# HGRN chunk scores computed query-major, masked in one predicated copy, then transposed back on TensorE

A Trainium2 kernel in Tile, reviewed for correctness before it was run.

## The reference

~~~python
import math
import jax, jax.numpy as jnp
from jax import lax
import numpy as np
D_MODEL = 1024
BATCH = 1
SEQ = 1024
DEPTH = 1
N_META = 16
SSM_WIDTH = 1024
SSM_GROUP = 16
SSM_GROUPS = SSM_WIDTH // SSM_GROUP
SSM_STATE = 64
DT_MIN = 1e-3
DT_MAX = 1e-1
HGRN_WIDTH = 1024
HGRN_HEAD_DIM = 128
HGRN_HEADS = HGRN_WIDTH // HGRN_HEAD_DIM
HGRN_CHUNK = 16
D_FF = 2816
CONV_WIDTH = 3
EPS = 1e-6
IN_COLS = SSM_WIDTH + 4 * HGRN_WIDTH + 2 * D_MODEL
kernel_name = 'hybrid_s5_hgrn2_gated_merge_block'
def rmsnorm(x, g):
    xf = x.astype(jnp.float32)
    y = xf * lax.rsqrt(jnp.mean(xf * xf, axis=-1, keepdims=True) + EPS)
    return (y * g.astype(jnp.float32)).astype(x.dtype)
def _complex_affine_combine(e1, e2):
    a1r, a1i, b1r, b1i = e1
    a2r, a2i, b2r, b2i = e2
    ar = a1r * a2r - a1i * a2i
    ai = a1r * a2i + a1i * a2r
    br = a2r * b1r - a2i * b1i + b2r
    bi = a2r * b1i + a2i * b1r + b2i
    return ar, ai, br, bi
def s5_mixer(u, lam_re, lam_im, log_dt, b_re, b_im, c_re, c_im, d_skip, w_glu):
    bsz, L, _ = u.shape
    uf = u.astype(jnp.float32).reshape(bsz, L, SSM_GROUPS, SSM_GROUP)
    lr = lam_re.astype(jnp.float32)
    li = lam_im.astype(jnp.float32)
    dt = jnp.exp(log_dt.astype(jnp.float32))[:, None]
    mag = jnp.exp(lr * dt)
    ab_re = mag * jnp.cos(li * dt)
    ab_im = mag * jnp.sin(li * dt)
    den = lr * lr + li * li
    nr = ab_re - 1.0
    coef_re = (nr * lr + ab_im * li) / den
    coef_im = (ab_im * lr - nr * li) / den
    br = b_re.astype(jnp.float32)
    bi = b_im.astype(jnp.float32)
    bb_re = coef_re[..., None] * br - coef_im[..., None] * bi
    bb_im = coef_re[..., None] * bi + coef_im[..., None] * br
    v_re = jnp.einsum('blgh,gph->blgp', uf, bb_re)
    v_im = jnp.einsum('blgh,gph->blgp', uf, bb_im)
    a_re = jnp.broadcast_to(ab_re[None, None], (1, L, SSM_GROUPS, SSM_STATE))
    a_im = jnp.broadcast_to(ab_im[None, None], (1, L, SSM_GROUPS, SSM_STATE))
    _, _, s_re, s_im = lax.associative_scan(_complex_affine_combine, (a_re, a_im, v_re, v_im), axis=1)
    y = (jnp.einsum('blgp,ghp->blgh', s_re, c_re.astype(jnp.float32))
         - jnp.einsum('blgp,ghp->blgh', s_im, c_im.astype(jnp.float32))
         + d_skip.astype(jnp.float32).reshape(SSM_GROUPS, SSM_GROUP) * uf)
    y = jax.nn.gelu(y.reshape(bsz, L, SSM_WIDTH)).astype(u.dtype)
    return y * jax.nn.sigmoid(y @ w_glu)
def hgrn2_mixer(q, f_logit, i_in, og, lb, norm_g):
    bsz, L, _ = q.shape
    n_chunks = L // HGRN_CHUNK
    def heads(t):
        return t.reshape(bsz, n_chunks, HGRN_CHUNK, HGRN_HEADS, HGRN_HEAD_DIM).transpose(1, 0, 3, 2, 4)
    lbf = lb.astype(jnp.float32)
    f = lbf + (1.0 - lbf) * jax.nn.sigmoid(f_logit.astype(jnp.float32))
    log_f = jnp.log(f)
    qh = heads(q.astype(jnp.float32))
    kh = heads(1.0 - f)
    vh = heads(i_in.astype(jnp.float32))
    cum = jnp.cumsum(heads(log_f), axis=3)
    q_in = qh * jnp.exp(cum)
    k_in = kh * jnp.exp(-cum)
    k_out = kh * jnp.exp(cum[..., -1:, :] - cum)
    chunk_decay = jnp.exp(cum[..., -1, :])
    causal = jnp.tril(jnp.ones((HGRN_CHUNK, HGRN_CHUNK), dtype=bool))
    def chunk_step(state, xs):
        qi, ki, ko, v, dec = xs
        scores = jnp.where(causal, jnp.einsum('bhtd,bhsd->bhts', qi, ki), 0.0)
        o = jnp.einsum('bhts,bhsv->bhtv', scores, v) + jnp.einsum('bhtd,bhdv->bhtv', qi, state)
        state = dec[..., None] * state + jnp.einsum('bhsd,bhsv->bhdv', ko, v)
        return state, o
    init = jnp.zeros((bsz, HGRN_HEADS, HGRN_HEAD_DIM, HGRN_HEAD_DIM), jnp.float32)
    _, o = lax.scan(chunk_step, init, (q_in, k_in, k_out, vh, chunk_decay))
    o = o.transpose(1, 0, 3, 2, 4).reshape(bsz, L, HGRN_HEADS, HGRN_HEAD_DIM)
    o = o * lax.rsqrt(jnp.mean(o * o, axis=-1, keepdims=True) + EPS) * norm_g.astype(jnp.float32)
    o = o.reshape(bsz, L, HGRN_WIDTH).astype(q.dtype)
    return o * jax.nn.silu(og)
def causal_dwconv(u, w, b):
    L = u.shape[1]
    up = jnp.pad(u, ((0, 0), (CONV_WIDTH - 1, 0), (0, 0)))
    out = b
    for j in range(CONV_WIDTH):
        out = out + up[:, j:j + L, :] * w[j]
    return out
def setup_inputs(seed: int = 0) -> dict:
    key = jax.random.key(seed)
    ks = jax.random.split(key, 24)
    f32 = jnp.float32
    def nrm(k, shape, scale):
        return jax.random.normal(k, shape, f32) * scale
    n_idx = jnp.arange(SSM_STATE, dtype=f32)
    return {
        'x': nrm(ks[0], (BATCH, SEQ, D_MODEL), 1.0),
        'meta_tokens': nrm(ks[1], (N_META, D_MODEL), 1.0),
        'mix_norm_g': 1.0 + nrm(ks[2], (DEPTH, D_MODEL), 0.02),
        'w_in': nrm(ks[3], (DEPTH, D_MODEL, IN_COLS), D_MODEL ** -0.5),
        'ssm_lambda_re': -0.5 + nrm(ks[4], (DEPTH, SSM_GROUPS, SSM_STATE), 0.01),
        'ssm_lambda_im': math.pi * n_idx + nrm(ks[5], (DEPTH, SSM_GROUPS, SSM_STATE), 0.01),
        'ssm_log_dt': jax.random.uniform(ks[6], (DEPTH, SSM_GROUPS), f32, math.log(DT_MIN), math.log(DT_MAX)),
        'ssm_b_re': nrm(ks[7], (DEPTH, SSM_GROUPS, SSM_STATE, SSM_GROUP), (2 * SSM_GROUP) ** -0.5),
        'ssm_b_im': nrm(ks[8], (DEPTH, SSM_GROUPS, SSM_STATE, SSM_GROUP), (2 * SSM_GROUP) ** -0.5),
        'ssm_c_re': nrm(ks[9], (DEPTH, SSM_GROUPS, SSM_GROUP, SSM_STATE), SSM_STATE ** -0.5),
        'ssm_c_im': nrm(ks[10], (DEPTH, SSM_GROUPS, SSM_GROUP, SSM_STATE), SSM_STATE ** -0.5),
        'ssm_d': nrm(ks[11], (DEPTH, SSM_WIDTH), 1.0),
        'ssm_w_glu': nrm(ks[12], (DEPTH, SSM_WIDTH, SSM_WIDTH), SSM_WIDTH ** -0.5),
        'w_ssm_proj': nrm(ks[13], (DEPTH, SSM_WIDTH, D_MODEL), SSM_WIDTH ** -0.5),
        'hgrn_lb_logits': nrm(ks[14], (DEPTH + 1, HGRN_WIDTH), 0.1),
        'hgrn_norm_g': 1.0 + nrm(ks[15], (DEPTH, HGRN_HEAD_DIM), 0.02),
        'w_hgrn_proj': nrm(ks[16], (DEPTH, HGRN_WIDTH, D_MODEL), HGRN_WIDTH ** -0.5),
        'w_out': nrm(ks[17], (DEPTH, D_MODEL, D_MODEL), D_MODEL ** -0.5),
        'ffn_norm_g': 1.0 + nrm(ks[18], (DEPTH, D_MODEL), 0.02),
        'w_up': nrm(ks[19], (DEPTH, D_MODEL, 2 * D_FF), D_MODEL ** -0.5),
        'conv_w': nrm(ks[20], (DEPTH, CONV_WIDTH, 2 * D_FF), CONV_WIDTH ** -0.5),
        'conv_b': nrm(ks[21], (DEPTH, 2 * D_FF), 0.01),
        'w_down': nrm(ks[22], (DEPTH, D_FF, D_MODEL), D_FF ** -0.5),
        'final_norm_g': 1.0 + nrm(ks[23], (D_MODEL,), 0.02),
    }
def reference(x, meta_tokens, mix_norm_g, w_in, ssm_lambda_re, ssm_lambda_im, ssm_log_dt,
              ssm_b_re, ssm_b_im, ssm_c_re, ssm_c_im, ssm_d, ssm_w_glu, w_ssm_proj,
              hgrn_lb_logits, hgrn_norm_g, w_hgrn_proj, w_out, ffn_norm_g, w_up, conv_w,
              conv_b, w_down, final_norm_g):
    bsz = x.shape[0]
    meta = jnp.broadcast_to(meta_tokens.astype(x.dtype)[None], (bsz, N_META, D_MODEL))
    h = jnp.concatenate([meta, x], axis=1)
    lower_bounds = jnp.cumsum(jax.nn.softmax(hgrn_lb_logits.astype(jnp.float32), axis=0), axis=0)
    o1 = SSM_WIDTH
    o2 = o1 + HGRN_WIDTH
    o3 = o2 + HGRN_WIDTH
    o4 = o3 + HGRN_WIDTH
    o5 = o4 + HGRN_WIDTH
    o6 = o5 + D_MODEL
    for l in range(DEPTH):
        z = rmsnorm(h, mix_norm_g[l])
        p = z @ w_in[l]
        y_a = s5_mixer(p[..., :o1], ssm_lambda_re[l], ssm_lambda_im[l], ssm_log_dt[l],
                       ssm_b_re[l], ssm_b_im[l], ssm_c_re[l], ssm_c_im[l], ssm_d[l], ssm_w_glu[l])
        y_b = hgrn2_mixer(p[..., o1:o2], p[..., o2:o3], p[..., o3:o4], p[..., o4:o5],
                          lower_bounds[l], hgrn_norm_g[l])
        merged = (jax.nn.sigmoid(p[..., o5:o6]) * (y_a @ w_ssm_proj[l])
                  + jax.nn.sigmoid(p[..., o6:]) * (y_b @ w_hgrn_proj[l]))
        h = h + merged @ w_out[l]
        z = rmsnorm(h, ffn_norm_g[l])
        u = causal_dwconv(z @ w_up[l], conv_w[l], conv_b[l])
        h = h + (jax.nn.silu(u[..., :D_FF]) * u[..., D_FF:]) @ w_down[l]
    return rmsnorm(h[:, N_META:], final_norm_g)
_drawn_inputs = setup_inputs
def setup_inputs(seed=0):
    import zlib
    import numpy as np
    out = dict(_drawn_inputs(seed))
    spreads = {}
    factors = {'mix_norm_g': 3.572,
     'ssm_lambda_re': 64.0,
     'ssm_lambda_im': 25.256,
     'ssm_log_dt': 25.84,
     'ssm_b_re': 36.152,
     'ssm_b_im': 35.768,
     'ssm_c_re': 35.968,
     'ssm_c_im': 35.872,
     'hgrn_norm_g': 8.0,
     'ffn_norm_g': 12.265,
     'conv_b': 23.195,
     'final_norm_g': 8.447}
    for name, (base, spread) in spreads.items():
        noise = np.random.default_rng([zlib.crc32(name.encode()), seed]).standard_normal(out[name].shape)
        drawn = base * np.exp(spread * noise) if base else spread * noise
        out[name] = __import__('jax').numpy.asarray(drawn.astype(out[name].dtype))
    for name, factor in factors.items():
        out[name] = (out[name] * factor).astype(out[name].dtype)
    return out
~~~

## The kernel before

This version passed the check below.

Parts that the change does not touch are left out, as marked.

~~~python
import math
from contextlib import ExitStack
import concourse.bass as bass
import concourse.tile as tile
from concourse import mybir
from concourse.masks import make_identity
from concourse._compat import with_exitstack
F32 = mybir.dt.float32
F32R = mybir.dt.float32r
I32 = mybir.dt.int32
U8 = mybir.dt.uint8
BF16 = mybir.dt.bfloat16
AF = mybir.ActivationFunctionType
ALU = mybir.AluOpType
MUL, ADD, SUB, MAX, MIN = ALU.mult, ALU.add, ALU.subtract, ALU.max, ALU.min
DRAM = bass.MemoryType.DRAM
PSUM = bass.MemoryType.PSUM
P = 128
D = 1024
NK = D // P
NM = 16
NT = D + NM
T0 = 14
N1 = NT - T0
FF = 2816
NF = FF // P
EPS = 1e-6
TC = 8
NC = NT // TC
NTL = [(0, 344), (344, 344), (688, 352)]
N1L = [(0, 342), (342, 342), (684, 342)]
HB = 528
NPO = (0, 2, 4, 5)
NJ0 = 2
NHH = 12
KN = 640
NGATE = (3, 1, 1, 1, 1, 1, 1, 1, 6)
NWARM = 9
MAGIC = 12582912.0
# ... lines 40 to 49 left out
):
    nc = tc.nc
    WQ = nc.sync
    V, S, G, PE, SY = nc.vector, nc.scalar, nc.gpsimd, nc.tensor, nc.sync
# ... lines 54 to 64 left out
    def scan(o, a, b, init, op0, op1):
        V.tensor_tensor_scan(out=o, data0=a, data1=b, initial=init, op0=op0, op1=op1)
    def bc(ap, ax, shape):
        return ap.unsqueeze(ax).to_broadcast(shape)
    const = ctx.enter_context(tc.tile_pool(name="const", bufs=1))
    wpool = ctx.enter_context(tc.tile_pool(name="wpool", bufs=2))
    psums = [tc.alloc_tile_pool(name="psum1", bufs=1, space=PSUM)]
    dram = ctx.enter_context(tc.tile_pool(name="dram", bufs=1, space=DRAM))
    def cst(shape, name, dt=F32):
        return const.tile(shape, dt, name=name)
    def pj():
        return psums[-1].tile([P, 512], F32, tag="pj", name="pj", bufs=7 if len(psums) == 1 else 3)
    def sm():
        return psums[-1].tile([P, 512], F32, tag="sm", name="sm", bufs=1 if len(psums) == 1 else 5)
    phase1 = ExitStack()
    phase1.enter_context(tc.manual_schedule())
    ident = cst([P, P], "ident")
    make_identity(nc, ident)
    ones1 = cst([P, 1], "ones1")
    G.memset(ones1, 1.0)
# ... lines 85 to 94 left out
    def token_rstd(acc, n, dst, pool):
        nt = (n + P - 1) // P
        last = n - (nt - 1) * P
        ps = sm()
        for i in range(nt):
            m = min(P, n - P * i)
            for j, a in enumerate(acc):
                PE.matmul(
                    ps[:m, i : i + 1], a[:, P * i : P * i + m], ones1, start=(j == 0), stop=(j == len(acc) - 1)
                )
        v, y, t, h = (pool.tile([P, 9], F32, name=f"tr{j}_{n}", tag=f"tr{j}") for j in range(4))
# ... lines 106 to 110 left out
        for b in range(0, n, 512):
            w = min(512, n - b)
            ps = sm()
            for i in range(b // P, (b + w + P - 1) // P):
                m = min(P, n - P * i)
                o = P * i - b
                PE.matmul(
                    ps[:, o : o + m], y[:m, i : i + 1].to_broadcast([m, P]), ident[:m, :m], start=True, stop=True
                )
            S.copy(out=dst[:, b : b + w], in_=ps[:, :w])
            yield
    def step(g, n=1):
        for _ in range(n):
            next(g, None)
    def load_raw(src):
        raw = wpool.tile([P, NK, P], F32, tag="wr", name="wr")
# ... lines 127 to 130 left out
    def split_w(raw):
        hi = wpool.tile([P, NK, P], F32R, tag="wh", name="wh")
        lo = wpool.tile([P, NK, P], F32R, tag="wl", name="wl")
        S.copy(out=hi, in_=raw)
        tt(V, lo, raw, hi.bitcast(F32), SUB)
        return hi, lo
    def proj_tile(hl, ah, al, off, s, l):
# ... lines 138 to 140 left out
        for k in range(NK):
            for w, x in ((hi, ah), (hi, al), (lo, ah)):
                PE.matmul(
                    ps[:, :l], w[:, k, :], x[:, k, off + s : off + s + l], start=(n == 0), stop=(n == 3 * NK - 1)
                )
# ... lines 146 to 155 left out
    slot_a = tc.alloc_tile_pool(name="slot_a", bufs=1, side="right")
    ah = slot_a.tile([P, NK, NT], F32R, name="ah")
    al = slot_a.tile([P, NK, NT], F32R, name="al")
    u_d = [dram.tile([P, TC, NC], F32, name=f"u_d{b}") for b in range(NK)]
    y_d = [dram.tile([P, TC, NC - 1], F32, name=f"y_d{b}") for b in range(NK)]
    yb_d = [dram.tile([P, N1], F32, name=f"yb_d{b}") for b in range(NK)]
    ga_d = [dram.tile([P, N1], F32, name=f"ga_d{b}") for b in range(2 * NK)]
    t_d = [dram.tile([P, 32, NC], F32, name=f"t_d{i}") for i in range(3)]
    ap_d = dram.tile([TC, 2, 64, 64], F32, name="ap_d")
    s5c = tc.alloc_tile_pool(name="s5c", bufs=1)
    XK = s5c.tile([P, 64, 9], F32, name="XK")
    YK = s5c.tile([P, 64, 9], F32, name="YK")
    X2 = s5c.tile([P, 64], F32, name="X2")
    Y2 = s5c.tile([P, 64], F32, name="Y2")
    r8 = s5c.tile([P, 64], F32, name="r8")
    mV = s5c.tile([P, HB], BF16, name="mV")
    mC = s5c.tile([P, HB], BF16, name="mC")
    mE = s5c.tile([P, HB], BF16, name="mE")
    cmask = s5c.tile([P, P], U8, name="cmask")
    lbs = s5c.tile([P, 2, NK], F32, name="lbs")
    c0 = s5c.tile([P, NK], F32, name="c0")
    c1 = s5c.tile([P, NK], F32, name="c1")
    hgh = s5c.tile([P, 1], F32, name="hgh")
    dds = s5c.tile([16, 64], F32, name="dds")
    p1 = tc.alloc_tile_pool(name="p1", bufs=1, side="right")
    p0 = tc.alloc_tile_pool(name="p0", bufs=1)
    accs = [p0.tile([P, NT], F32, name=f"acc{i}") for i in range(2)]
    rstd = p0.tile([P, NT], F32, name="rstd")
    def masks():
        for m, starts in ((mV, [(0, 32)]), (mC, []), (mE, [(31, 32)])):
            G.memset(m, 0.0)
            for a, st in starts:
                G.memset(m[:, 0:512].rearrange("p (a b) -> p a b", b=st)[:, :, a : a + 1], 1.0)
        G.memset(mV[:, 512:513], 1.0)
        G.memset(mV[:, 16:528].rearrange("p (a b) -> p a b", b=128)[:, :, 0:1], 1.0)
        G.memset(mC[:, 0:1], 1.0)
        G.memset(mC[:, 16:528].rearrange("p (a b) -> p a b", b=128)[:, :, 0:1], 1.0)
        G.memset(mE[:, 16:528].rearrange("p (a b) -> p a b", b=128)[:, :, 127:128], 1.0)
        G.memset(mE[:, 15:16], 1.0)
        cmf = p1.tile([P, P], F32, name="cmf")
        G.memset(cmf, 1.0)
        for r in range(4):
            R = slice(32 * r, 32 * r + 32)
            G.affine_select(
                out=cmf[R, 0:32], in_=cmf[R, 0:32], pattern=[[1, 32]], compare_op=ALU.is_ge, fill=0.0, base=0,
                channel_multiplier=-1,
            )
        V.tensor_copy(out=cmask, in_=cmf)
    def small_consts():
        SY.dma_start(lbs, lbl)
        SY.dma_start(hgh, hgn)
        SY.dma_start(dds, dd)
        yield
        ts(V, hgh, hgh, 0.5, MUL)
        df = p1.tile([P, NK], F32, name="lbdf")
        tt(V, df, lbs[:, 0, :], lbs[:, 1, :], SUB)
        act(df, df, AF.Tanh, scale=0.5)
        ts(V, df, df, 0.5, MUL, 0.5, ADD)
        ts(V, c0, df, 0.5, MUL, 0.5, ADD)
        ts(V, c1, df, -0.5, MUL, 0.5, ADD)
    def cmul(e, orr, oi, ar, ai, br, bi, t1, t2):
        tt(e, t1, ar, br, MUL)
        tt(e, t2, ai, bi, MUL)
        tt(e, orr, t1, t2, SUB)
        tt(e, t1, ar, bi, MUL)
        tt(e, t2, ai, br, MUL)
        tt(e, oi, t1, t2, ADD)
    def s5_params():
        W = 160
        def pt(name):
            return p1.tile([P, W], F32, name=name)
        EP = p1.tile([P, 8, 2, 32], F32, name="EP")
        lr, li, dt = pt("lr"), pt("li"), pt("dt")
        SY.dma_start(lr, lre)
        SY.dma_start(li, lim)
        SY.dma_start(dt, ldt)
        yield
        n, r, q = pt("pn"), pt("pr"), pt("pq")
        def exp_(o, x):
            ts(V, x, x, -87.0, MAX, 88.0, MIN)
            ts(V, n, x, LOG2E, MUL, MAGIC, ADD)
            ts(V, n, n, -MAGIC, ADD)
            stt(V, r, n, -LN2H, x, MUL, ADD)
            stt(V, r, n, -LN2L, r, MUL, ADD)
            cs = [1.0 / math.factorial(i) for i in range(8)]
            ts(V, q, r, cs[7], MUL)
# ... lines 242 to 275 left out
        yield
        L2, L1, L3 = slice(0, 64), slice(64, 128), slice(128, 160)
        e = [(cs[:, L3], sn[:, L3])]
        w1, w2 = h2[:, 0:32], h2[:, 32:64]
        for i in range(10):
            c, s = e[-1]
            if i < 2:
                nx = p1.tile([P, 2, 32], F32, name=f"ex{i}")
# ... lines 284 to 302 left out
        pw = p1.tile([P, 2, 9, W], F32, name="pw")
        t1 = p1.tile([P, 4, W], F32, name="pt1")
        t2 = p1.tile([P, 4, W], F32, name="pt2")
# ... lines 306 to 310 left out
        for m in (1, 2, 4):
            br = bc(pw[:, 0, m, :], 1, [P, m, W])
            bi = bc(pw[:, 1, m, :], 1, [P, m, W])
            cmul(
                V, pw[:, 0, m + 1 : 2 * m + 1, :], pw[:, 1, m + 1 : 2 * m + 1, :], pw[:, 0, 1 : m + 1, :],
# ... lines 316 to 334 left out
        LO, HI = slice(0, 64), slice(64, 128)
# ... lines 336 to 348 left out
        apw = p1.tile([64, 2, TC, 64], F32, name="apw")
        t3, t4 = (t[LO].rearrange("p a b -> p (a b)")[:, 0 : TC * 64].rearrange("p (a b) -> p a b", a=TC) for t in (t1, t2))
        cmul(
            V, apw[:, 0], apw[:, 1], pw[LO, 0, 0:TC, L1], pw[LO, 1, 0:TC, L1], bc(cre[LO, L1], 1, [64, TC, 64]),
            bc(cim[LO, L1], 1, [64, TC, 64]), t3, t4,
        )
        for j in range(TC):
            SY.dma_start(ap_d[j].rearrange("r g p -> g r p"), apw[:, :, TC - 1 - j, :])
    def s5_tables(EP, a, e):
        tC = tb.tile([P, 16, NC], F32, name=f"tC{a}")
        tS = tb.tile([P, 16, NC], F32, name=f"tS{a}")
        t1 = tb.tile([P, 16, 32], F32, name=f"t1{a}")
        t2 = tb.tile([P, 16, 32], F32, name=f"t2{a}")
        cols = slice(16 * a, 16 * a + 16)
        e.memset(tC[:, :, 0:1], 1.0)
        e.memset(tS[:, :, 0:1], 0.0)
# ... lines 365 to 387 left out
    uts = [p1.tile([P, TC, NC], F32, tag="ut", name="ut", bufs=3) for _ in range(2)]
# ... lines 389 to 391 left out
    V.memset(accs[1][:, 0:256], 0.0)
    wps = sm()
    for i in range(NWARM):
        PE.matmul(wps, warm[:, 0:P], warm, start=True, stop=True)
    def w3(pool, n):
        return [pool.tile([P, NK, P], d, tag=t, name=t, bufs=n) for t, d in (("wr", F32), ("wh", F32R), ("wl", F32R))]
# ... lines 398 to 401 left out
    xrs = [p0.tile([P, NT], F32, name=f"xr{k}") for k in range(NK)]
    def chunk(w3_, pst, k):
        raw, hi, lo = w3_
        for n, (w, x) in enumerate(((hi, ah), (lo, ah), (hi, al))):
            for ps, (s, l) in zip(pst, NTL):
                PE.matmul(
                    ps[:, :l], w[:, k, :], x[:, k, s : s + l], start=(k == 0 and n == 0), stop=(k == NK - 1 and n == 2)
                )
    def b01(i, k):
        chunk(w01[i], pss[i], k)
    def evac_u(ut, pst):
        for ps, (s, l) in zip(pst, NTL):
            S.copy(out=part(ut, s, l), in_=by_j(ps[:, :l]))
    def split_into(w3_):
        raw, hi, lo = w3_
        S.copy(out=hi, in_=raw)
        tt(V, lo, raw, hi.bitcast(F32), SUB)
    def square(k):
        on_pool = k in (0, 2, 4)
        a = accs[0 if on_pool else 1]
        d = a if k < 2 else p0.tile([P, NT], F32, tag="sq", name="sq", bufs=2)
# ... lines 423 to 432 left out
    for k in range(NK):
        for i, (raw, hi, lo) in enumerate(w01):
            if k % 2 == i:
                c = slice(k - i, k - i + 2)
                WQ.dma_start(raw[:, c, :], wi[i][:, c, :])
        xr = xrs[k]
# ... lines 439 to 444 left out
    for k in range(NK):
        for i, (raw, hi, lo) in enumerate(w01):
            if k % 2 == i:
                c = slice(k - i, k - i + 2)
                S.copy(out=hi[:, c, :], in_=raw[:, c, :])
                tt(V, lo[:, c, :], raw[:, c, :], hi[:, c, :].bitcast(F32), SUB)
        for s, l in x_cols(k):
            e = slice(s, s + l)
            act(ah[:, k, e], xrs[k][:, e], AF.Copy, scale=g1s[:, k : k + 1])
            stt(V, al[:, k, e], xrs[k][:, e], g1s[:, k : k + 1], ah[:, k, e].bitcast(F32), MUL, SUB)
# ... lines 455 to 475 left out
    def renorm(k):
        S.copy(out=ah[:, k, :], in_=xrs[k])
        tt(V, al[:, k, :], xrs[k], ah[:, k, :].bitcast(F32), SUB)
    ps23 = [banks(), banks()]
# ... lines 480 to 492 left out
    for i in (2, 3):
        uts.append(p1.tile([P, TC, NC], F32, tag="ut", name="ut", bufs=3))
# ... lines 495 to 500 left out
    def u_tile(b, ut, s, l):
        S.copy(out=part(ut, s, l), in_=by_j(proj_tile(hl, ah, al, 0, s, l)))
    hpa = tc.alloc_tile_pool(name="hpa", bufs=1, reuse_waits="tile")
    tb = tc.alloc_tile_pool(name="tb", bufs=1, side="right")
    step(consts)
    for b in range(4, NK):
        if b > 4:
            hl = load_w(wi[b])
        ut = p1.tile([P, TC, NC], F32, tag="ut", name="ut", bufs=3)
# ... lines 510 to 516 left out
    def full(h, name):
        return hps[h % 2].tile([P, NT + 1], F32, tag="hf", name=name, bufs=4)
    def half(name):
        return hps[1].tile([P, HB], F32, tag="hh", name=name, bufs=NHH)
    def ev_copy(dst):
        def f(ps, s, l):
            S.copy(out=dst[:, s : s + l], in_=ps)
        return f
    def ev_tanh(dst):
# ... lines 526 to 528 left out
    def hgrn_proj_in(h, st):
        vT, f, q, gt = (full(h, n) for n in ("vT", "f", "q", "gt"))
        st.extend((q, f, vT, gt))
        def ev_silu(ps, s, l):
            th = hpa.tile([P, 342], F32, tag="hs", name="th", bufs=3)
            act(th, ps, AF.Tanh, scale=0.5)
            S.copy(out=gt[:, s : s + l], in_=ps)
            stt(V, gt[:, s : s + l], th, 1.0, gt[:, s : s + l], ADD, MUL)
        yield from proj_steps(wi[24 + h], ah, al, 0, NTL, ev_copy(vT))
# ... lines 538 to 541 left out
        yield from proj_steps(wi[32 + h], ah, al, T0, N1L, ev_silu)
    def chunks(ap):
        return ap.rearrange("p (n b) -> p n b", n=4)
    def o_norm(po, n, m, gt, cols, carry_o0=None):
        ss = hps[1].tile([P, 4], F32, tag="n0", name="ss", bufs=2)
# ... lines 547 to 549 left out
        y, t, hh = (hps[1].tile([P, 4], F32, tag=f"n{j}", name=f"n{j}", bufs=2) for j in (1, 2, 3))
        ts(V, ss[:m, :n], ss[:m, :n], 1.0 / P, MUL, EPS, ADD)
        rsqrt(y[:m, :n], ss[:m, :n], t[:m, :n], hh[:m, :n])
        on = half("on")
        tt(
            V, on[:m, : n * P].rearrange("p (n b) -> p n b", n=n), po[:m, : n * P].rearrange("p (n b) -> p n b", n=n),
            bc(y[:m, :n], 2, [m, n, P]), MUL,
        )
        def fin():
            pb = sm()
            for i in range(n):
                PE.transpose(pb[:, i * m : (i + 1) * m], on[:m, i * P : (i + 1) * P], ident[:m, :m])
            g = gt[:, cols : cols + n * m]
            stt(V, g, pb[:, : n * m], hgh, g, MUL, MUL)
        return fin
    def hgrn_mix(h, hh, carry, q, f, vT, gt):
        if True:
            x0 = 512 * hh
            fx = f[:, x0 : x0 + HB]
            k, Vp, Wp, Cp = half("k"), half("V"), half("W"), half("C")
# ... lines 570 to 573 left out
            vtok = half("vtok")
            pv = sm()
            for n in range(4):
                PE.transpose(pv[:, n * P : (n + 1) * P], vT[:, x0 + 16 + n * P : x0 + 16 + (n + 1) * P], ident)
            S.copy(out=vtok[:, 0:512], in_=pv)
            yield
            q4 = q[:, x0 + 2 : x0 + 514].rearrange("p (a b) -> p a b", b=32)
            V4 = Vp[:, 16:528].rearrange("p (a b) -> p a b", b=32)
            W4 = Wp[:, 16:528].rearrange("p (a b) -> p a b", b=32)
            Rt, Qb, ko = half("R"), half("Qb"), half("ko")
            R4 = Rt[:, 0:512].rearrange("p (a b) -> p a b", b=32)
            Q4 = Qb[:, 0:512].rearrange("p (a b) -> p a b", b=32)
            V.reciprocal(out=R4[:, :, 0:16], in_=W4[:, :, 0:16])
            V.reciprocal(out=R4[:, :, 16:32], in_=V4[:, :, 16:32])
            K6 = Kb[:, 0 : 4 * KN].rearrange("p (n i w) -> p n i w", n=4, w=160)
            def by32(ap):
                return ap.rearrange("p (n i w) -> p n i w", n=4, w=32)
            tt(V, K6[:, :, :, 0:32], by32(k[:, 0:512]), by32(Wp[:, 0:512]), MUL)
            K4 = Kb[:, 16 : 16 + 4 * KN].rearrange("p (n e) -> p n e", n=4)
            V3 = chunks(Vp[:, 16:528])
            for i in (1, 2, 3):
                w = 32 * i - 16
# ... lines 596 to 598 left out
                )
            ko3 = chunks(ko[:, 0:512])
            tt(
                V, ko3[:, :, 0:112], K4[:, :, 384 : 384 + 112], V3[:, :, 127:128].to_broadcast([P, 4, 112]), MUL,
            )
            tt(V, ko3[:, :, 112:128], chunks(k[:, 16:528])[:, :, 112:128], chunks(Wp[:, 16:528])[:, :, 112:128], MUL)
            yield
            tt(V, K6[:, :, :, 32:48], by32(k[:, 16:528])[:, :, :, 16:32], by32(Rt[:, 0:512])[:, :, :, 16:32], MUL)
            tt(V, Q4[:, :, 0:16], q4[:, :, 0:16], R4[:, :, 0:16], MUL)
            tt(V, Q4[:, :, 16:32], q4[:, :, 16:32], V4[:, :, 16:32], MUL)
            pk = sm()
            nn = 4 if hh == 0 else 3
            for n in range(nn):
                PE.transpose(pk[:, n * P : (n + 1) * P], ko[:, n * P : (n + 1) * P], ident)
            kot = half("kot")
            S.copy(out=kot[:, : nn * P], in_=pk[:, : nn * P])
            if hh == 0:
                m0 = hps[1].tile([P, 4], F32, tag="m0", name="m0", bufs=1)
                V.reciprocal(out=m0[:, 0:2], in_=Wp[:, 14:16])
                tt(V, m0[:, 2:4], m0[:, 0:2], q[:, 0:2], MUL)
                p0 = sm()
                PE.transpose(p0[:16, 0:P], vT[:, 0:16], ident)
                PE.transpose(p0[:16, P : 2 * P], Kb[:, 0:16], ident)
                PE.matmul(p0[:16, 2 * P : 2 * P + 2], Kb[:, 0:16], m0[:, 2:4], start=True, stop=True)
                vk0 = hps[1].tile([16, 2 * P], F32, tag="vk0", name="vk0", bufs=1)
                S.copy(out=vk0, in_=p0[:16, 0 : 2 * P])
                s0 = hps[1].tile([16, 2], F32, tag="s0", name="s0", bufs=1)
                tt(V, s0, p0[:16, 2 * P : 2 * P + 2], m16, MUL)
                po0 = sm()
                PE.matmul(po0[:, P : 2 * P], vk0[:, P : 2 * P], vk0[:, 0:P], start=True, stop=True)
                PE.matmul(po0[:2, 0:P], s0, vk0[:, 0:P], start=True, stop=True)
            yield
            pp = sm()
            for n in range(nn):
                PE.matmul(
                    pp[:, n * P : (n + 1) * P], kot[:, n * P : (n + 1) * P], vtok[:, n * P : (n + 1) * P], start=True,
                    stop=True,
                )
            St = half("St")
            if hh == 0:
                S.copy(out=St[:, 0:P], in_=po0[:, P : 2 * P])
                o_norm(po0, 1, 2, gt, 0)()
            else:
                V.tensor_copy(out=St[:, 0:P], in_=carry)
            for n in range(nn):
                dst = carry if n == 3 else St[:, (n + 1) * P : (n + 2) * P]
                x = 16 + n * P + 127
                stt(V, dst, St[:, n * P : (n + 1) * P], Cp[:, x : x + 1], pp[:, n * P : (n + 1) * P], MUL, ADD)
            tt(V, Cp[:, 16:528], Cp[:, 16:528], q[:, x0 + 2 : x0 + 514], MUL)
            psc = sm()
            for n in range(4):
                for i in range(4):
                    e = 16 + KN * n + 128 * i
                    m = 32 * (i + 1)
                    PE.matmul(
                        psc[:m, n * P + 32 * i : n * P + 32 * i + 32], Kb[:, e : e + m],
                        Qb[:, n * P + 32 * i : n * P + 32 * i + 32], start=True, stop=True,
                    )
            sT = sTs[hh]
            for r in range(4):
                R = slice(32 * r, 32 * r + 32)
                w = P - 32 * r
                V.copy_predicated(
                    out=sT[R, :, 32 * r : P], mask=bc(cmask[R, 0:w], 1, [32, 4, w]),
                    data=psc[R, :].rearrange("p (n b) -> p n b", n=4)[:, :, 32 * r : P],
                )
            yield
            po = sm()
            for n in range(4):
                c = slice(n * P, (n + 1) * P)
                PE.matmul(po[:, c], sT[:, n, :], vtok[:, c], start=True, stop=False)
                PE.matmul(po[:, c], Cp[:, 16 + n * P : 16 + (n + 1) * P], St[:, c], start=False, stop=True)
            fin = o_norm(po, 4, P, gt, 2 + x0)
            yield
            fin()
        if hh == 1:
            SY.dma_start(yb_d[h], gt[:, 0:N1])
    def s5_half(hb):
        b, gs = hb // 2, hb % 2
        g0 = 8 * b + 4 * gs
        c0_ = 64 * gs
        Ct = sp.tile([P, 4, NC], F32, tag="ct", name="Ct")
        St = sp.tile([P, 4, NC], F32, tag="st", name="St")
        rows = slice(64 * gs, 64 * gs + 64)
        for dst, i, r in ((Ct, 0, 0), (Ct, 0, 64), (St, 1, 0), (St, 2, 64)):
            SY.dma_start(dst[r : r + 64], t_d[i][rows, 4 * b : 4 * b + 4, :])
        U = sp.tile([P, 4, NC], F32, tag="run", name="U", bufs=4)
        for g in range(4):
            SY.dma_start(U[:, g, :], u_d[b][c0_ + 16 * g : c0_ + 16 * g + 16].rearrange("h j c -> j h c"))
        Av = sp.tile([P, 2, 256], F32, tag="pt", name="Av", bufs=3)
        Bv = sp.tile([P, 2, 256], F32, tag="pt", name="Bv", bufs=3)
        for ri in range(2):
            SY.dma_start(
                Av[:, ri, :], ap_d[:, ri, g0 : g0 + 4, :].rearrange("j g p -> j (g p)").unsqueeze(1).to_broadcast([TC, 16, 256])
            )
            SY.dma_start(
                Bv[:, ri, :],
                bj[ri, :, g0 : g0 + 4, :].rearrange("h g p -> h (g p)").unsqueeze(0).to_broadcast([TC, 16, 256]),
            )
        W = sp.tile([P, 4, 2, 64], F32, tag="w", name="W")
        t1 = sp.tile([P, 4, 64], F32, tag="ptmp", name="t1", bufs=2)
        t2 = sp.tile([P, 4, 64], F32, tag="ptmp", name="t2", bufs=2)
        A = [Av[:, ri, :].rearrange("p (g x) -> p g x", g=4) for ri in range(2)]
        B = [Bv[:, ri, :].rearrange("p (g x) -> p g x", g=4) for ri in range(2)]
        cmul(V, W[:, :, 0, :], W[:, :, 1, :], A[0], A[1], B[0], B[1], t1, t2)
        bl = sp.tile([P, 2, 4, 16], F32, tag="bl", name="bl")
        cl = sp.tile([P, 2, 4, 16], F32, tag="cl", name="cl")
        SY.dma_start(bl, bp[:, :, g0 : g0 + 4, :])
        SY.dma_start(cl, cp[:, :, g0 : g0 + 4, :])
        Vk = sp.tile([P, 4, 9, 16], F32, tag="vk", name="Vk")
        vt = sp.tile([P, 4, 9, 16], F32, tag="pt", name="vt", bufs=3)
        gg = slice(g0, g0 + 4)
        sh = [P, 4, 9, 16]
        tt(V, Vk, cl[:, 0].unsqueeze(2).to_broadcast(sh), XK[:, gg, :].unsqueeze(3).to_broadcast(sh), MUL)
# ... lines 713 to 718 left out
        yield
        pk = sm()
        for g in range(4):
            PE.matmul(
                pk[:16, g * P : (g + 1) * P], bl[:, 0, g, :], Vk[:, g, 0:8, :].rearrange("p k h -> p (k h)"), start=True,
                stop=True,
            )
        kt = sp.tile([16, 4, P], F32, tag="pt", name="kt", bufs=3)
        S.copy(out=kt, in_=pk[:16, :].rearrange("p (g x) -> p g x", g=4))
        di = sp.tile([16, 4, 16], F32, tag="di", name="di")
        tt(V, di, bc(ident[:16, :16], 1, [16, 4, 16]), dds[:, g0 : g0 + 4].unsqueeze(2).to_broadcast([16, 4, 16]), MUL)
        tt(V, kt[:, :, 0:16], kt[:, :, 0:16], di, ADD)
        KT = KTs[0]
# ... lines 732 to 734 left out
        w = sp.tile([P, 4, NC], F32, tag="run", name="w", bufs=4)
        for a in range(2):
            pw_ = sm()
            for g in (2 * a, 2 * a + 1):
                PE.matmul(
                    pw_[:, (g - 2 * a) * NC : (g - 2 * a + 1) * NC], W[:, g].rearrange("p r x -> p (r x)"), U[:, g, :],
                    start=True, stop=True,
                )
            S.copy(out=w[:, 2 * a : 2 * a + 2, :], in_=pw_[:, : 2 * NC].rearrange("p (g c) -> p g c", g=2))
        x = sp.tile([P, 4, NC], F32, tag="run", name="x", bufs=4)
        def swap(o, i):
            SY.dma_start(o[0:64], i[64:128])
            SY.dma_start(o[64:128], i[0:64])
        ws = sp.tile([P, 4, NC], F32, tag="run", name="ws", bufs=4)
# ... lines 749 to 756 left out
        yield
        tt(V, w, x, Ct, MUL)
        tt(V, ws, ws, St, MUL)
        tt(V, w, w, ws, SUB)
        yield
        yo = sp.tile([P, 4, NC - 1], F32, tag="yo", name="yo")
        for a in range(2):
            py = sm()
            for g in (2 * a, 2 * a + 1):
                o = py[:, (g - 2 * a) * (NC - 1) : (g - 2 * a + 1) * (NC - 1)]
                PE.matmul(o, KT[:, g, :], U[:, g, 1:NC], start=True, stop=False)
                PE.matmul(
                    o, Vk[:, g, 1:9, :].rearrange("p k h -> p (k h)"), w[:, g, 0 : NC - 1], start=False, stop=True
                )
            act(
                yo[:, 2 * a : 2 * a + 2, :], py[:, : 2 * (NC - 1)].rearrange("p (g c) -> p g c", g=2),
                AF.Gelu_apprx_tanh,
            )
        for g in range(4):
            SY.dma_start(y_d[b][c0_ + 16 * g : c0_ + 16 * g + 16].rearrange("h t c -> t h c"), yo[:, g, :])
    m16 = cst([16, 2], "m16")
    G.memset(m16, 1.0)
    G.affine_select(
        out=m16, in_=m16, pattern=[[1, 2]], compare_op=ALU.is_ge, fill=0.0, base=T0, channel_multiplier=-1
    )
    def ga_steps(m):
        def ev(ps, s, l):
            g = hpa.tile([P, 342], F32, tag="hs", name="ga", bufs=3)
            act(g, ps, AF.Tanh, scale=0.5)
            SY.dma_start(ga_d[m][:, s : s + l], g)
        yield from proj_steps(wi[40 + m], ah, al, T0, N1L, ev)
    gates = iter(range(2 * NK))
    def gate_steps(n):
        for _ in range(n):
            yield from ga_steps(next(gates))
    def main_steps(h, st):
        if h < NK:
            yield from hgrn_proj_in(h, st)
        yield from gate_steps(NGATE[h])
    MIX0 = {0: 1, 1: 1, 2: 1, 3: 1, 5: 1, 6: 1}
    MIX1 = {4: 1, 5: 1, 7: 1, 8: 1, 10: 1, 11: 1}
    S5A = {0: 1, 2: 1, 3: 1, 4: 1, 5: 1, 6: 1}
    S5B = {8: 1, 9: 1, 10: 1, 11: 1, 12: 1, 13: 1}
    prev = []
    for _ in main_steps(0, prev):
        step(params)
        step(tabs[1])
    step(params, 99)
    step(tabs[1], 99)
    tb.release()
    p1.release()
    psums.pop().release()
    psums.append(None)
    psums.append(tc.alloc_tile_pool(name="psum2", bufs=1, space=PSUM, reuse_waits="tile"))
    sp = tc.alloc_tile_pool(name="sp", bufs=1, reuse_waits="tile")
    hp = tc.alloc_tile_pool(name="hp", bufs=1, reuse_waits="tile")
    hps.append(hp)
    Kb = hp.tile([P, 16 + 4 * KN], F32, name="Kb")
    sTs = [hp.tile([P, 4, P], F32, name=f"sT{i}") for i in range(2)]
    KTs = [sp.tile([P, 4, P], F32, name=f"KT{i}") for i in range(1)]
    for t in sTs + KTs:
        G.memset(t, 0.0)
    for h in range(1, NK + 1):
        st = []
        carry = hp.tile([P, P], F32, tag="carry", name="carry", bufs=2)
        fill = [
            (hgrn_mix(h - 1, 0, carry, *prev), MIX0), (hgrn_mix(h - 1, 1, carry, *prev), MIX1),
            (s5_half(2 * h - 2), S5A), (s5_half(2 * h - 1), S5B),
        ]
        for u, _ in enumerate(main_steps(h, st)):
            for g, when in fill:
                step(g, when.get(u, 0))
        for g, _ in fill:
            step(g, 99)
        prev = st
    hp.release()
    sp.release()
    hpa.release()
    s5c.release()
    t3 = tc.alloc_tile_pool(name="t3", reuse_waits="tile", bufs=4, side="right")
    slot_b = tc.alloc_tile_pool(name="slot_b", reuse_waits="tile", bufs=1)
    bh = slot_b.tile([P, NK, N1], F32R, name="bh")
    bl_ = slot_b.tile([P, NK, N1], F32R, name="bl_")
    slot_c = tc.alloc_tile_pool(name="slot_c", reuse_waits="tile", bufs=1)
    mc = slot_c.tile([P, NK, N1], F32, name="mc")
    def tmp(name):
        return t3.tile([P, TC * (NC - 1)], F32, tag="t3", name=name)
    for m in range(NK):
        SY.dma_start(mc[:, m, :], ga_d[NK + m])
        yr = tmp("yr")
        SY.dma_start(yr[:, 0:N1], yb_d[m])
        S.copy(out=bh[:, m, :], in_=yr[:, 0:N1])
        tt(V, bl_[:, m, :], yr[:, 0:N1], bh[:, m, :].bitcast(F32), SUB)
    def ynat(t):
        v = t.rearrange("p (t c) -> p c t", t=TC)
        return [(slice(0, 2), v[:, 0, 6:8]), (slice(2, N1), v[:, 1 : NC - 1, :])]
    def nat(ap, sl):
        a = ap[:, sl]
        return a if sl.start == 0 else a.rearrange("p (c t) -> p c t", t=TC)
    for m in range(NK):
# ... lines 857 to 861 left out
        for sl, v in ynat(yr):
            S.copy(out=nat(ah[:, m, 0:N1], sl), in_=v)
            tt(V, nat(al[:, m, 0:N1], sl), v, nat(ah[:, m, 0:N1], sl).bitcast(F32), SUB)
    for m in range(NK):
# ... lines 866 to 871 left out
        for sl, v in ynat(yr):
            stt(V, nat(th, slice(sl.start, sl.stop)), nat(th, sl), 1.0, v, ADD, MUL)
        act(bh[:, m, :], th[:, 0:N1], AF.Copy, scale=0.5)
        stt(V, bl_[:, m, :], th[:, 0:N1], 0.5, bh[:, m, :].bitcast(F32), MUL, SUB)
# ... lines 876 to 885 left out
    slot_h = tc.alloc_tile_pool(name="slot_h", reuse_waits="tile", bufs=1)
    ht = slot_h.tile([P, NK, D], F32, name="ht")
    rs2 = slot_h.tile([P, N1], F32, name="rs2")
    SY.dma_start(g2s, g2)
    acc = rs2
    for m in range(NK):
# ... lines 892 to 904 left out
        for a in range(2):
            pt_ = sm()
            for i in range(4):
                c = 2 + (4 * a + i) * P
                PE.transpose(pt_[:, i * P : (i + 1) * P], xr[:, c : c + P], ident)
            S.copy(
                out=ht[:, 4 * a : 4 * a + 4, m * P : (m + 1) * P], in_=pt_.rearrange("p (n b) -> p n b", n=4)
            )
# ... lines 913 to 915 left out
    fp = tc.alloc_tile_pool(name="fp", reuse_waits="tile", bufs=1, side="right")
    cws = fp.tile([P, 3, 2 * NF], F32, name="cws")
    cbs = fp.tile([P, 2 * NF], F32, name="cbs")
    epst = fp.tile([P, 1], F32, name="epst")
    G.memset(epst, EPS)
    gfb = fp.tile([P, D], F32, name="gfb")
# ... lines 922 to 924 left out
    def up(j, cuts=(slice(0, D),)):
        pre = fp.tile([P, N1], F32, tag="pre", name="pre", bufs=2)
# ... lines 927 to 931 left out
        u = fp.tile([P, D], F32, tag="u", name="u", bufs=4)
# ... lines 933 to 938 left out
    NP = NF // 2
    HALVES = (slice(0, D // 2), slice(D // 2, D))
    def final(i):
        ss, y, t, v = (fp.tile([P, 1], F32, tag=f"f{q}", name=f"f{q}", bufs=4) for q in range(4))
        jk = fp.tile([P, N1], F32, tag="pre", name="jk", bufs=2)
        o = fp.tile([P, D], F32, tag="u", name="o", bufs=4)
# ... lines 945 to 956 left out
        if i in NPO:
            act(o, o, AF.Copy, scale=y)
            SY.dma_start(rows, o)
            return
        for c in (slice(0, D),) if i < NK - 1 else HALVES:
            stt(V, o[:, c], ht[:, i, c], y, gfb[:, c], MUL, MUL)
            SY.dma_start(rows[:, c], o[:, c])
    for part in range(NP):
        acts, wds = [], []
        for j in (2 * part, 2 * part + 1):
            u1 = up(j)
            th = fp.tile([P, D], F32, tag="u", name="th", bufs=4)
            act(th, u1, AF.Tanh, scale=0.5)
            stt(V, u1, th, 1.0, u1, ADD, MUL)
            cuts = HALVES if j == NF - 1 else (slice(0, D),)
            u2 = up(NF + j, cuts)
            xh = fp.tile([P, D], F32R, tag="xh", name="xh", bufs=3)
            xl = fp.tile([P, D], F32R, tag="xl", name="xl", bufs=3)
# ... lines 975 to 979 left out
            wr = fp.tile([P, D], F32, tag="dr", name="dr", bufs=2)
            WQ.dma_start(wr, wdn[j])
            wh = fp.tile([P, D], F32R, tag="dh", name="dh", bufs=2)
            wl = fp.tile([P, D], F32R, tag="dl", name="dl", bufs=2)
            S.copy(out=wh, in_=wr)
            tt(V, wl, wr, wh.bitcast(F32), SUB)
            wds.append((wh, wl))
        def down(i, hf, ps, js):
            c = slice(512 * hf, 512 * hf + 512)
            for j in js:
                (xh, xl), (wh, wl) = acts[j], wds[j]
                for n, (a, w) in enumerate(((xh, wh), (xh, wl), (xl, wh))):
                    PE.matmul(
                        ps, a[:, i * P : (i + 1) * P], w[:, c], start=(j == 0 and n == 0), stop=(j == 1 and n == 2)
                    )
        def fold(i, hf, ps):
            c = slice(512 * hf, 512 * hf + 512)
            tt(V, ht[:, i, c], ht[:, i, c], ps, ADD)
        if part < NP - 1:
            for i in range(NK):
                for hf in range(2):
                    ps = sm()
                    down(i, hf, ps, (0, 1))
                    fold(i, hf, ps)
        else:
            with tc.manual_schedule():
                fins = []
                for i0, n in ((0, NJ0),) + tuple((i, 1) for i in range(NJ0, NK)):
                    grp = [(i, hf, pj() if hf else sm()) for i in range(i0, i0 + n) for hf in range(2)]
                    for g in grp:
                        down(*g, (0,))
# ... lines 1011 to 1064 left out
def kernel(**inputs):
# ... lines 1066 to 1072 left out
    for name, a in _layout(inputs).items():
        arrays[f"in_{name}_dram"] = a
        args.append(nc.dram_tensor(f"in_{name}_dram", a.shape, _mybir.dt.from_np(a.dtype), kind="ExternalInput").ap())
    args.append(nc.dram_tensor("out_0_dram", (D, D), F32, kind="ExternalOutput").ap())
    with _tile.TileContext(nc, schedule_with_timeline_sim=True) as tc:
        block_kernel(tc, *args)
    r = _run(nc, [arrays], core_ids=[0])
    return r.results[0]["out_0_dram"].reshape(1, D, D)
~~~

## The change

The change cuts VectorE work in the HGRN mixer. The score matmuls now put queries on partitions and keys on the free axis, each 32-query block filling its own 32-partition strip of the bank. A single full-width `copy_predicated` with a lower-triangular mask then replaces four staggered ones. TensorE transposes the masked scores back, ScalarE copies them into the spent `Rt` buffer, and the output matmul runs as before. `Kb` is zeroed once so that the wider key reads see zeros, and the step tables gain one slot for the extra stage.

~~~diff
--- before.py
+++ after.py
@@ -193,14 +193,11 @@
         G.memset(mE[:, 16:528].rearrange("p (a b) -> p a b", b=128)[:, :, 127:128], 1.0)
         G.memset(mE[:, 15:16], 1.0)
         cmf = p1.tile([P, P], F32, name="cmf")
         G.memset(cmf, 1.0)
-        for r in range(4):
-            R = slice(32 * r, 32 * r + 32)
-            G.affine_select(
-                out=cmf[R, 0:32], in_=cmf[R, 0:32], pattern=[[1, 32]], compare_op=ALU.is_ge, fill=0.0, base=0,
-                channel_multiplier=-1,
-            )
+        G.affine_select(
+            out=cmf, in_=cmf, pattern=[[-1, P]], compare_op=ALU.is_ge, fill=0.0, base=0, channel_multiplier=1
+        )
         V.tensor_copy(out=cmask, in_=cmf)
     def small_consts():
         SY.dma_start(lbs, lbl)
         SY.dma_start(hgh, hgn)
@@ -648,21 +645,21 @@
             psc = sm()
             for n in range(4):
                 for i in range(4):
                     e = 16 + KN * n + 128 * i
-                    m = 32 * (i + 1)
+                    q0 = n * P + 32 * i
                     PE.matmul(
-                        psc[:m, n * P + 32 * i : n * P + 32 * i + 32], Kb[:, e : e + m],
-                        Qb[:, n * P + 32 * i : n * P + 32 * i + 32], start=True, stop=True,
+                        psc[32 * i : 32 * i + 32, n * P : (n + 1) * P], Qb[:, q0 : q0 + 32], Kb[:, e : e + P],
+                        start=True, stop=True,
                     )
-            sT = sTs[hh]
-            for r in range(4):
-                R = slice(32 * r, 32 * r + 32)
-                w = P - 32 * r
-                V.copy_predicated(
-                    out=sT[R, :, 32 * r : P], mask=bc(cmask[R, 0:w], 1, [32, 4, w]),
-                    data=psc[R, :].rearrange("p (n b) -> p n b", n=4)[:, :, 32 * r : P],
-                )
+            sS = sTs[hh]
+            V.copy_predicated(out=sS, mask=bc(cmask, 1, [P, 4, P]), data=chunks(psc))
+            yield
+            pT = sm()
+            for n in range(4):
+                PE.transpose(pT[:, n * P : (n + 1) * P], sS[:, n, :], ident)
+            sT = Rt[:, 0:512].rearrange("p (n b) -> p n b", n=4)
+            S.copy(out=sT, in_=chunks(pT))
             yield
             po = sm()
             for n in range(4):
                 c = slice(n * P, (n + 1) * P)
@@ -792,10 +789,10 @@
     def main_steps(h, st):
         if h < NK:
             yield from hgrn_proj_in(h, st)
         yield from gate_steps(NGATE[h])
-    MIX0 = {0: 1, 1: 1, 2: 1, 3: 1, 5: 1, 6: 1}
-    MIX1 = {4: 1, 5: 1, 7: 1, 8: 1, 10: 1, 11: 1}
+    MIX0 = {0: 1, 1: 1, 2: 1, 3: 1, 4: 1, 5: 1, 6: 1}
+    MIX1 = {4: 1, 5: 1, 7: 1, 8: 1, 9: 1, 10: 1, 11: 1}
     S5A = {0: 1, 2: 1, 3: 1, 4: 1, 5: 1, 6: 1}
     S5B = {8: 1, 9: 1, 10: 1, 11: 1, 12: 1, 13: 1}
     prev = []
     for _ in main_steps(0, prev):
@@ -813,9 +810,9 @@
     hps.append(hp)
     Kb = hp.tile([P, 16 + 4 * KN], F32, name="Kb")
     sTs = [hp.tile([P, 4, P], F32, name=f"sT{i}") for i in range(2)]
     KTs = [sp.tile([P, 4, P], F32, name=f"KT{i}") for i in range(1)]
-    for t in sTs + KTs:
+    for t in [Kb] + sTs + KTs:
         G.memset(t, 0.0)
     for h in range(1, NK + 1):
         st = []
         carry = hp.tile([P, P], F32, tag="carry", name="carry", bufs=2)
~~~

## The check

The check is the build for the chip, then a run in the instruction-level simulator with its race detector on. The run must end, and the outputs must be finite and agree with the reference within bounds. The ways it can end:

A. it passes
B. a data race: two accesses to the same memory (SBUF, PSUM or DRAM) that nothing orders, a PSUM bank conflict among them
C. a semaphore race: a wait that different increments can meet, or an increment or clear that is not ordered with a wait and can change what the wait sees
D. deadlock or hang: instructions wait on each other for ever, whether the build finds the cycle, the simulator stops, or the run times out
E. NaN or inf turns up in an output or on the way
F. wrong values: finite, but they differ from the reference by more than the check allows
G. a read of memory that was never written or still holds another tile's data, or an access out of bounds
H. the build refuses the kernel: no space, an operand or instruction that the hardware rules do not allow, or a check of the builder such as low-precision accumulation
I. the chip stops the program with an error

## The review, before the run

**Matmul placement (least trusted).** The old code wrote `psc[:m, ...]`, always from partition 0. The new code writes `psc[32 * i : 32 * i + 32, n * P : (n + 1) * P]`, so outputs start at 0, 32, 64 and 96 with M=32 and K=128.
- No `tile_position` is passed, so the builder must derive the column tile from the output's start partition.
- No other visible matmul or transpose starts an output anywhere but 0.
- The Trainium skill's TensorE page lists 0/32/64/96 as column positions. Its column-only measurement stops at three tiles, however, and its bus table marks quadrant 3 as not supported.
- A 4×4 packing is reported there, so the array can do it. Whether the builder accepts 96 from the slice alone is closed by no line here. A refusal would come at `i == 3` of the first mix.

**Key reads.** `Kb[:, e : e + P]` has `e = 16 + 640n + 128i`. Relative to `16 + 640n`, the `K6` writes cover -16..32, 144..192, 304..352 and 464..512. The `K4` prefixes for i=1,2,3 should cover 128..144, 256..304 and 384..464; that store is partly hidden. Reads of 0..128, 128..256, 256..384 and 384..512 therefore also touch 32..128, 192..256 and 352..384. Only `for t in [Kb] + sTs + KTs: G.memset(t, 0.0)` writes those, and nothing overwrites them later. The last read ends at 2448 of 2576. Safe.

**Mask.** `pattern=[[-1, P]]` with `channel_multiplier=1` keeps 1 where p - j >= 0, that is key <= query. This fits the query-major layout. The strict upper triangle of `sTs[hh]` is never written after the memset, so it stays zero across heads.

**PSUM contents.** The 16 matmuls cover all 128 partitions and 512 columns of `psc` before the predicated copy reads them. Every one is `start=True, stop=True` and none accumulates, so clearing written-bits loses nothing. `copy_predicated` has one PSUM data input and the same mask broadcast form as the old r=0 case.

**Transpose and output.** `PE.transpose(pT[...], sS[:, n, :], ident)` gives [key, query]. `sT[:, n, :]` is then the same `lhsT` as before, with contraction over keys. Algebra and precision are unchanged.

**Reuse of `Rt`.** VectorE last reads it for `K6[:, :, :, 32:48]` and `Q4[:, :, 0:16]`, in the third stage. ScalarE overwrites it in the fifth and PE reads it in the sixth. Tile tracks all three on one tile, which now simply lives longer.

**`hh` slots (NHH = 12).** At unit 4, mix0 holds `Cp`, `vtok`, `St` and `Rt`, and mix1 adds `k`, `V`, `W`, `C` and `vtok`, which makes 9. At unit 5 the `po` matmuls finish mix0's four before `on` is allocated. Then mix1's `R`, `Qb` and `ko` make 9 with `on`. No slot deadlock.

**Steps.** There are now six visible yields, hence seven segments. `MIX0` and `MIX1` each have seven entries. At unit 4 mix0 runs before mix1, and `carry` is still written by mix0's fourth segment at unit 3, before mix1 reads it at unit 8.

**PSUM slots.** `psc` and `pT` are each consumed within their own segment. At most about four `sm` banks of five are live (`po0`, `pp`, `pb`, `psc`).

**Races.** `Kb` is read by `psc` at unit 3 and rewritten at unit 5 under tracked dependencies. `sS` goes VectorE to PE, `pT` goes PE to ScalarE and `sT` goes ScalarE to PE, all through tiles. The change adds no manual semaphore.

**NaN.** The extra products are zero times a finite `Qb`, and the masked in-block products were already computed before.

Data, scheduling and layout close. The unclosed suspicion is the matmul output at partition 96.

Chances: A 0.42, B 0.01, C 0.01, D 0.02, E 0.01, F 0.03, G 0.02, H 0.47, I 0.01.

Forecast: H

## The result

The version passed the check. It also gave the right result on a Trainium2 chip.

## An earlier try

An earlier version of this change read memory that it had not written, or went out of bounds:

~~~text
RuntimeError: Attempt to read data for psum tensor sm_2314 (id: 62) accessed memory that's potentially conflicting with
  - pj_498 (line 76, id: 17)
  - pj_1447 (line 76, id: 31)
  - pj_1858 (line 76, id: 45)
~~~

From that version to this one:

~~~diff
--- before.py
+++ after.py
@@ -641,21 +641,21 @@
                 dst = carry if n == 3 else St[:, (n + 1) * P : (n + 2) * P]
                 x = 16 + n * P + 127
                 stt(V, dst, St[:, n * P : (n + 1) * P], Cp[:, x : x + 1], pp[:, n * P : (n + 1) * P], MUL, ADD)
             tt(V, Cp[:, 16:528], Cp[:, 16:528], q[:, x0 + 2 : x0 + 514], MUL)
             psc = sm()
             for n in range(4):
                 for i in range(4):
                     e = 16 + KN * n + 128 * i
                     q0 = n * P + 32 * i
-                    m = 32 * (i + 1)
                     PE.matmul(
-                        psc[32 * i : m, n * P : n * P + m], Qb[:, q0 : q0 + 32], Kb[:, e : e + m], start=True, stop=True
+                        psc[32 * i : 32 * i + 32, n * P : (n + 1) * P], Qb[:, q0 : q0 + 32], Kb[:, e : e + P],
+                        start=True, stop=True,
                     )
             sS = sTs[hh]
             V.copy_predicated(out=sS, mask=bc(cmask, 1, [P, 4, P]), data=chunks(psc))
             yield
             pT = sm()
             for n in range(4):
                 PE.transpose(pT[:, n * P : (n + 1) * P], sS[:, n, :], ident)
             sT = Rt[:, 0:512].rearrange("p (n b) -> p n b", n=4)
             S.copy(out=sT, in_=chunks(pT))
@@ -805,19 +805,19 @@
     psums.pop().release()
     psums.append(None)
     psums.append(tc.alloc_tile_pool(name="psum2", bufs=1, space=PSUM, reuse_waits="tile"))
     sp = tc.alloc_tile_pool(name="sp", bufs=1, reuse_waits="tile")
     hp = tc.alloc_tile_pool(name="hp", bufs=1, reuse_waits="tile")
     hps.append(hp)
     Kb = hp.tile([P, 16 + 4 * KN], F32, name="Kb")
     sTs = [hp.tile([P, 4, P], F32, name=f"sT{i}") for i in range(2)]
     KTs = [sp.tile([P, 4, P], F32, name=f"KT{i}") for i in range(1)]
-    for t in sTs + KTs:
+    for t in [Kb] + sTs + KTs:
         G.memset(t, 0.0)
     for h in range(1, NK + 1):
         st = []
         carry = hp.tile([P, P], F32, tag="carry", name="carry", bufs=2)
         fill = [
             (hgrn_mix(h - 1, 0, carry, *prev), MIX0), (hgrn_mix(h - 1, 1, carry, *prev), MIX1),
             (s5_half(2 * h - 2), S5A), (s5_half(2 * h - 1), S5B),
         ]
         for u, _ in enumerate(main_steps(h, st)):
~~~

## Which parts matter

Each of these was run through the same check:

- the change without its part at lines 197 to 202 (from `for r in range(4):`) of the kernel before: gave wrong values ("output 0 (1, 1024, 1024): relative error 1.374e+00 (under 2e-2 is asked for); farthest at (0, 797, 244): 43.00841522216797 for -19.365819931030273")
- the change without its part at lines 652 to 664 (from `m = 32 * (i + 1)`) of the kernel before: gave wrong values ("output 0 (1, 1024, 1024): relative error 1.374e+00 (under 2e-2 is asked for); farthest at (0, 797, 244): 43.0084114074707 for -19.365819931030273")
- the change without its part at lines 796 to 797 (from `MIX0 = {0: 1, 1: 1, 2: 1, 3: 1, 5: 1, 6: 1}`) of the kernel before: passed the check

## Why

**Score bank `psc`.** `V.copy_predicated(out=sS, mask=bc(cmask, 1, [P, 4, P]), data=chunks(psc))` takes all 128 partitions and 512 columns as data.
- Each matmul now writes `psc[32 * i : 32 * i + 32, n * P : (n + 1) * P]`. Four strips of 32 partitions times four groups of 128 columns fill the bank exactly.
- The earlier try wrote only `psc[32 * i : m, n * P : n * P + m]` with `m = 32 * (i + 1)`. In each 128-column group that left 96, 64 and 32 columns unwritten in strips 0, 1 and 2.
- That try stopped on a read of `sm_2314` that conflicted with old `pj` tiles. A false mask element did not excuse the read of its data.
- The message names only an `sm` tile. `psc` is the fit because it is the only PSUM tile whose writes differ between the two versions.

**Key buffer `Kb`.** Filling the bank means reading `Kb[:, e : e + P]` instead of `Kb[:, e : e + m]`.
- Relative to `16 + 640n`, this adds columns 32..128, 192..256 and 352..384.
- No visible write in the mixer reaches those columns, so `for t in [Kb] + sTs + KTs:` is what writes them. The zeros survive every head.
- The new products are zero and fall where the mask is false. Without the memset the matmuls would read bytes that this tile never wrote; that was not run.

**Mask and score layout.** These two must change together. The new `cmf` keeps p - j >= 0, which is key <= query when queries are on partitions. Either part left out gives the same printed error, 1.374e+00, farthest at row 797.
- That row is token 813, and 797 = 6 * 128 + 29, so it is query 29 of the first 32-query block of its chunk.
- With the old mask on the new scores, the row keeps keys 29, 30 and 31. Later keys are allowed by that mask but score zero from the cleared `Kb`.
- With the new mask on the old key-major scores, keys k >= 29 of the first strip are kept, again 29 to 31.
- The right set is 0 to 29. The two convolution neighbours, queries 27 and 28, lie in the same block and go wrong in the same way. This explains why 43.008415 and 43.008411 nearly agree.

**Column position and written-bits.** Output strips start at partitions 0, 32, 64 and 96. The Trainium skill's page "TensorE: Matmul & The Clock Gate" says the output's start partition picks the column tile and lists 96 among the starts. The build accepted it, and the chip agreed. Every score matmul is `start=True, stop=True`, so a cleared bit spoils no partial sum.

**Transpose and `Rt`.** `PE.transpose(pT[...], sS[:, n, :], ident)` restores key-major order, so the `po` matmul keeps its contraction. Entries above the diagonal in `sS` stay zero from the memset, since the mask never selects them.
- `S.copy(out=sT, in_=chunks(pT))` overwrites `Rt` after its last VectorE use, in the `K6` and `Q4` products.
- Tile orders those accesses because they are all views of one tile. A read of `R4` placed after this copy would have got scores; not run.

**Step tables.** The change without the new `MIX0` and `MIX1` passed. `step(g, 99)` drains whatever segment is left, so the extra slot is scheduling and not correctness.

**Not settled.** No run drops the `Kb` memset alone from the final version, or gives `sT` its own buffer. No speed figure is shown.

## On a chip

A simulator pass alone leaves open how silicon treats four column tiles writing disjoint partitions of one PSUM bank; the Trainium skill's page "PSUM — Partial Sum Buffer" quotes the vendor as allowing this for column tiles but not for row tiles. Here the run on a Trainium2 chip also gave the right result, which agrees with that account for this kernel; whether the column tiles in fact overlapped in time is not shown.

## The review in hindsight

The forecast was H and the version passed. The step that went wrong is the 0.47 put on a refusal after "Whether the builder accepts 96 from the slice alone is closed by no line here"; that no visible line of the kernel closed it was true. The absence of another example in the kernel was treated as evidence against a documented form.

The page the review cites says the output's start partition is the column tile. It lists 96, and its 4×4 packing of 16 tiles must use the fourth column. The quadrant-3 remark that weighed against it describes `xbus_sel`, a field the page places on these instructions for trn1, moved elsewhere on trn2.

No run contradicts the rest. "The 16 matmuls cover all 128 partitions and 512 columns of `psc` before the predicated copy reads them" is exactly the point on which the earlier try failed. The `Kb` gaps were counted correctly, and the memset was named as what covers them.

## What to carry to other kernels

When several predicated copies become one wide copy, check that the data operand is fully written, false-mask elements included; the earlier try failed there. If the cure is to widen the producing matmuls, list the extra operand columns they read and find the line that writes them. When a layout flips between key-major and query-major, a causal mask must flip in the same change; here either half alone gave wrong values. An operand form that the hardware notes allow should not be forecast as a refusal merely because the kernel has no other example of it.
